# A change to a kernel

A Trainium2 kernel in Tile. Each change is traced through the code before it is run; then its result is given, and at the end why.

## The inputs

From the reference program:

~~~python
D_MODEL = 1024
BATCH = 1
SEQ = 256
DEPTH = 2
EPS = 1e-6
MIX_WIDTH = 512
N_BRANCH = 4
RET_HEADS = 4
RET_DK = MIX_WIDTH // RET_HEADS
RET_DV = MIX_WIDTH // RET_HEADS
RET_CHUNK = 128
ROPE_BASE = 10000.0
CONV_CH = MIX_WIDTH
CONV_WIDTH = 31
GMLP_CH = MIX_WIDTH
GMLP_GROUPS = 4
GMLP_GROUP_CH = GMLP_CH // GMLP_GROUPS
GMLP_CHUNK = 128
SWA_HEADS = 8
SWA_KV_HEADS = 2
SWA_GROUP = SWA_HEADS // SWA_KV_HEADS
SWA_HEAD_DIM = MIX_WIDTH // SWA_HEADS
SWA_WINDOW = 128
SWA_BLOCK = 128
REL_BUCKETS = 32
REL_MAX_DIST = 128
D_FF = ((8 * D_MODEL + 3 * 256 - 1) // (3 * 256)) * 256
RET_COLS = 4 * MIX_WIDTH
CONV_COLS = 2 * CONV_CH
GMLP_COLS = 2 * GMLP_CH
SWA_COLS = (SWA_HEADS + 2 * SWA_KV_HEADS) * SWA_HEAD_DIM
GATE_COLS = N_BRANCH * D_MODEL
IN_COLS = RET_COLS + CONV_COLS + GMLP_COLS + SWA_COLS + GATE_COLS
IN_SPLITS = [RET_COLS, RET_COLS + CONV_COLS, RET_COLS + CONV_COLS + GMLP_COLS,
             RET_COLS + CONV_COLS + GMLP_COLS + SWA_COLS]
~~~

The reference program's inputs, by name, type and shape:

~~~text
x: float32 [1, 256, 1024]
rel_bias: float32 [32, 8]
norm1_g: float32 [2, 1024]
w_in: float32 [2, 1024, 8960]
ret_gn_g: float32 [2, 512]
conv_w: float32 [2, 31, 1, 512]
conv_b: float32 [2, 512]
conv_ln_g: float32 [2, 512]
conv_ln_b: float32 [2, 512]
gmlp_ln_g: float32 [2, 512]
gmlp_ln_b: float32 [2, 512]
gmlp_ws: float32 [2, 4, 128, 128]
gmlp_bs: float32 [2, 4, 128]
swa_q_g: float32 [2, 64]
swa_k_g: float32 [2, 64]
swa_sinks: float32 [2, 8]
w_branch: float32 [2, 4, 512, 1024]
w_out: float32 [2, 1024, 1024]
norm2_g: float32 [2, 1024]
w_ffn_in: float32 [2, 1024, 5632]
w_ffn_out: float32 [2, 2816, 1024]
~~~

## The kernel

This version passes the check below. Parts that the changes do not touch are left out, as marked.

~~~python
import math
from contextlib import ExitStack
import concourse.bass as bass
import concourse.tile as tile
from concourse import mybir
from concourse._compat import with_exitstack
F32 = mybir.dt.float32
BF16 = mybir.dt.bfloat16
F32R = mybir.dt.float32r
AF = mybir.ActivationFunctionType
ALU = mybir.AluOpType
PSUM = bass.MemoryType.PSUM
DRAM = bass.MemoryType.DRAM
P = 128
D = 1024
T = 2
L = 2
W = 512
D_FF = 2816
TAPS = 31
EPS = 1e-6
NEG = -1e30
ROT_Q, ROT_K, RET_V, RET_G = 0, 512, 1024, 1536
CONV_A, CONV_G, GM_U, GM_V = 2048, 2560, 3072, 3584
SWA_Q, SWA_KV, GATES = 4096, 4608, 4864
BRANCHES = (3, 0, 2, 1)
FF_CHUNKS = (512, 512, 512, 512, 512, 256)
UNIT = 2048
LEAD = 96
REL, COPIES = 32, 16
C_QG, C_KG, C_CB, C_LG, C_LB, C_GB, C_SK, C_CW = 0, 1, 2, 6, 10, 14, 18, 26
NCOLS = C_CW + 4 * TAPS
K_COS, K_SIN, K_DEC, K_TRI = 0, 256, 512, 2048
NCONST = 2176
def unit_plan():
    plan = []
    def cols(mat, c0):
        plan.append((mat, 0, c0, 4, 512))
        plan.append((mat, 512, c0, 4, 512))
    cols("w_in", SWA_Q)
    plan.append(("w_in", 0, SWA_KV, 8, 256))
    for c0 in (CONV_A, CONV_G, ROT_Q, ROT_K, RET_V, RET_G, GM_V, GM_U):
        cols("w_in", c0)
    for b in BRANCHES:
        for n in range(2):
            cols("w_in", GATES + b * D + n * 512)
        for n in range(2):
            plan.append((f"w_branch{b}", 0, n * 512, 4, 512))
    for n in range(2):
        cols("w_out", n * 512)
    def ff_in(j):
        for base in (0, D_FF):
            if j == 0:
                cols("w_ffn_in", base)
            else:
                for c in range(0, FF_CHUNKS[j], 256):
                    plan.append(("w_ffn_in", 0, base + j * 512 + c, 8, 256))
    def ff_out(j):
        for r in range(0, FF_CHUNKS[j], 256):
            plan.append(("w_ffn_out", j * 512 + r, 0, 2, 1024))
    ff_in(0)
    for j in range(1, len(FF_CHUNKS)):
# ... lines 63 to 66 left out
PLAN = unit_plan()
NU = len(PLAN)
class Kernel:
    def __init__(self, ctx, tc, a, out):
        self.tc, self.nc, self.a, self.out = tc, tc.nc, a, out
        pool = lambda name, **k: ctx.enter_context(tc.tile_pool(name=name, **k))
# ... lines 73 to 75 left out
        self.hl = pool("hl", bufs=8)
        self.raw = pool("raw", bufs=6)
        self.wk = pool("wk", bufs=10)
        self.b8 = pool("b8", bufs=2)
        self.cp = pool("cp", bufs=1)
        self.sm = pool("sm", bufs=4)
# ... lines 82 to 86 left out
    def pin(self, dma):
        self.tc.keep_in_program_order(dma)
    def fetch(self, i):
        l, u = divmod(i, NU)
        _, _, _, kb, n = PLAN[u]
        halves = []
        for s in range(2):
            h = self.hl.tile([P, UNIT // 2], F32R, tag="h", name="wh")
            lo = self.hl.tile([P, UNIT // 2], F32R, tag="l", name="wl")
            src = self.raw.tile([P, UNIT // 2], F32, tag="raw", name="raw")
            dma = self.nc.sync.dma_start(out=src, in_=self.a["wu"][l, u, s])
            if i < PINNED:
                self.pin(dma)
            halves.append((h, lo, src))
        self.units[i] = (halves, kb, n)
        return halves
    def part(self, h, lo, src):
        nc = self.nc
        nc.scalar.copy(h, src)
        nc.vector.tensor_tensor(out=lo, in0=src, in1=h.bitcast(F32), op=ALU.subtract)
    def ahead(self, upto):
        while self.next_load < min(upto, L * NU):
            for half in self.fetch(self.next_load):
                self.part(*half)
            self.next_load += 1
    def take(self, n):
        i = self.pos
        self.pos += n
        self.ahead(self.pos + LOOK)
        return [self.units.pop(i + k) for k in range(n)]
    def mm(self, ps, act, k, unit, uk, n0, n, start, stop):
        nc = self.nc
        halves, kb, width = unit
        per = kb // 2
        h, lo, _ = halves[uk // per]
        c = (uk % per) * width + n0
        hs, ls = h[:, c : c + n], lo[:, c : c + n]
        xh, xl = act[:, 0, k, :], act[:, 1, k, :]
        nc.tensor.matmul(ps, xh, hs, start=start, stop=False)
        nc.tensor.matmul(ps, xh, ls, start=False, stop=False)
        nc.tensor.matmul(ps, xl, hs, start=False, stop=stop)
    def half(self, ps, act, half, k0, per, n, first=False, last=False):
        h, lo, _ = half
        for p, (a, w) in enumerate(((0, h), (1, h), (0, lo))):
            for i in range(per):
                self.nc.tensor.matmul(
                    ps, act[:, a, k0 + i, :], w[:, i * n : (i + 1) * n],
                    start=first and p == 0 and i == 0, stop=last and p == 2 and i == per - 1,
                )
    def cols(self, act, t, units, ps, k0=0, last=8):
        n = units[0][2]
        k = k0
        for u in units:
            for uk in range(u[1]):
                self.mm(ps[:, :n], act[t], k, u, uk, 0, n, k == 0, k == last - 1)
                k += 1
    def bank(self, pool=None, tag="mid"):
        return (pool or self.mid).tile([P, 512], F32, tag=tag, name=tag)
    def abank(self):
        return self.bank(self.acc, "acc")
    def work(self, name):
        return self.wk.tile([P, 512], F32, tag="wk", name=name)
    def small(self, name, n=10):
        return self.sm.tile([P, n], F32, tag="s" + str(n), name=name, bufs=4)
    def transpose4(self, src):
        ps = self.bank()
        for b in range(4):
            self.nc.tensor.transpose(ps[:, b * P : (b + 1) * P], src[:, b * P : (b + 1) * P], self.ident)
        return ps
    def split(self, dst, k0, src, scale):
        nc = self.nc
        h, lo = dst[:, 0, k0 : k0 + 4, :], dst[:, 1, k0 : k0 + 4, :]
        s = src.rearrange("p (k m) -> p k m", k=4)
        nc.scalar.activation(h, s, AF.Copy, scale=scale)
# ... lines 161 to 166 left out
    def rsqrt(self, out, v):
        n = v.shape[1]
        self.nc.gpsimd.tensor_tensor(out=out, in0=v, in1=self.nhalf[:, :n], op=ALU.pow)
    def y_tile(self):
        return self.yp.tile([P, T, 2, 4, P], F32R, tag="yT", name="yT")
    def mmT(self, ps, unit, uk, c0, k, start, stop):
        nc = self.nc
        halves, kb, width = unit
        per = kb // 2
        h, lo, _ = halves[uk // per]
# ... lines 177 to 184 left out
        )
    def colsT(self, unit, c0):
        ps = self.bank()
        for k in range(8):
            self.mmT(ps, unit, k, c0, k, k == 0, k == 7)
        return ps
    def fold(self, dst, i, ps):
        out = dst.rearrange("p (t b m) -> p t b m", t=T, b=2)[:, :, i, :]
        main, low = (ps[:, n : n + T * P].rearrange("p (t m) -> p t m", t=T) for n in (0, T * P))
        self.nc.scalar.copy(out, low)
        self.nc.vector.tensor_tensor(out=out, in0=main, in1=out, op=ALU.add)
    def norm_sums(self, t, dve=False):
        nc = self.nc
        x = self.x[t]
        ms = self.small("ms")
        junk = [self.work("hn") for _ in range(2)]
        for n in range(2):
            xs = x[:, n * 512 : (n + 1) * 512]
            if dve and n == 1:
                nc.vector.tensor_tensor_reduce(
                    out=junk[n], in0=xs, in1=xs, scale=1.0 / D, scalar=0.0,
                    op0=ALU.mult, op1=ALU.add, accum_out=ms[:, n : n + 1],
                )
            else:
                nc.scalar.activation(junk[n], xs, AF.Square, scale=1.0 / 32.0, accum_out=ms[:, n : n + 1])
        nc.vector.tensor_scalar(
            out=ms[:, 2:3], in0=ms[:, 0:1], scalar1=ms[:, 1:2], scalar2=EPS, op0=ALU.add, op1=ALU.add
        )
        self.rsqrt(ms[:, 3:4], ms[:, 2:3])
        return ms, junk
    def norm_scale(self, t, sums, g):
        ms, hn = sums
        for n in range(2):
            self.nc.vector.scalar_tensor_tensor(
                out=hn[n], in0=self.x[t][:, n * 512 : (n + 1) * 512], scalar=ms[:, 3:4], in1=g[n],
                op0=ALU.mult, op1=ALU.mult,
            )
        return hn
    def norm(self, t):
        hn = self.norm_scale(t, self.norm_sums(t), [self.ng[:, n * 512 : (n + 1) * 512] for n in range(2)])
        def late():
            hT = self.hT[:, t]
            for n in range(2):
                self.split(hT, 4 * n, self.transpose4(hn[n]), 1.0)
            return hT
        return late
    def load_norm(self, l, which):
        g = self.cp.tile([P, D], F32, tag="ng", name="ng")
        self.pin(self.nc.sync.dma_start(out=g, in_=self.a["norms"][l, which : which + 1, :].broadcast_to([P, D])))
        return g
    def setup(self):
        nc, cp, a = self.nc, self.cp, self.a
        self.x = [cp.tile([P, D], F32, name=f"x{t}") for t in range(T)]
        self.hT = self.ht.tile([P, T, 2, 8, P], F32R, name="hT")
        self.ident = cp.tile([P, P], F32, name="ident")
        self.nhalf = self.lead.tile([P, LEAD], F32, name="nhalf")
        self.ones = self.sm.tile([1, P], F32, tag="jk", name="ones", bufs=1)
        nc.gpsimd.memset(self.ones, 1.0)
        nc.gpsimd.memset(self.nhalf, -0.5)
        self.uT = cp.tile([P, 4, TAPS - 1 + T * P], F32, name="uT")
        nc.gpsimd.memset(self.uT[:, :, : TAPS - 1], 0.0)
    def opening(self):
        nc, a, pin = self.nc, self.a, self.pin
        self.setup()
        nc.scalar.dma_start(out=self.ident, in_=a["ident"])
        for n in range(2):
            c = slice(n * 512, (n + 1) * 512)
            pin(nc.sync.dma_start(out=self.x[0][:, c], in_=a["x"][0:P, c]))
        grow = []
        for n in range(2):
            grow.append(self.wk.tile([1, W], F32, tag="wk", name="grow"))
            nc.scalar.dma_start(out=grow[n], in_=a["norms"][0, 0:1, n * 512 : (n + 1) * 512])
        relhot = self.wk.tile([REL + 1, 8 + 384], F32, tag="wk", name="relhot")
        nc.scalar.dma_start(out=relhot, in_=a["relhot"])
        w = [h for i in range(3) for h in self.fetch(i)]
        self.next_load = self.pos = 3
        pin(nc.sync.dma_start(out=self.x[1], in_=a["x"][P : 2 * P]))
        warm = self.wk.tile([P, W], BF16, tag="wk", name="warm")
        wide = self.sm.tile([REL + 1, COPIES, 8], F32, tag="kn", name="wide", bufs=2)
        EN = mybir.EngineType
        with self.tc.manual_schedule(engines={EN.PE, EN.Activation, EN.DVE, EN.Pool}):
            nc.vector.memset(warm, 0.0)
            idle = self.bank()
            def warm_up(n, width=W):
                for _ in range(n):
                    nc.tensor.matmul(idle[:, :width], warm[:, :P], warm[:, :width], start=True, stop=True)
            def high(i, pieces=1):
                h, _, src = w[i]
                for c in range(pieces):
                    s = slice(c * 1024 // pieces, (c + 1) * 1024 // pieces)
                    nc.scalar.copy(h[:, s], src[:, s])
            def low(i, pieces=1):
                h, lo, src = w[i]
                for c in range(pieces):
                    s = slice(c * 1024 // pieces, (c + 1) * 1024 // pieces)
                    nc.vector.tensor_tensor(out=lo[:, s], in0=src[:, s], in1=h[:, s].bitcast(F32), op=ALU.subtract)
            def split_parts(dst, k0, src):
                h, lo = dst[:, 0, k0 : k0 + 4, :], dst[:, 1, k0 : k0 + 4, :]
                v = src.rearrange("p (k m) -> p k m", k=4)
                return (
                    lambda: nc.scalar.copy(h, v),
                    lambda: nc.vector.tensor_tensor(out=lo, in0=v, in1=h.bitcast(F32), op=ALU.subtract),
                )
            warm_up(7)
            gps = [self.abank() for _ in range(2)]
            for n in range(2):
                nc.tensor.matmul(gps[n], self.ones, grow[n], start=True, stop=True)
            warm_up(3)
            ms = self.norm_sums(0, True)
            nc.gpsimd.tensor_copy(
                out=wide, in_=relhot[:, 0:8].unsqueeze(1).broadcast_to([REL + 1, COPIES, 8])
            )
            hn = self.norm_scale(0, ms, gps)
            h0, h1 = (self.hT[:, t] for t in range(T))
            parts = []
            for n in range(2):
                parts.append(split_parts(h0, 4 * n, self.transpose4(hn[n])))
                warm_up(1 + 2 * n, 256)
            parts[0][0]()
            high(0, 2)
            parts[1][0]()
            for i in range(1, 6):
                high(i)
            parts[0][1]()
            low(0, 2)
            low(1)
            parts[1][1]()
            low(2)
            low(3)
            low(4)
            ms = self.norm_sums(1)
            low(5)
            warm_up(2, 256)
            z = [(self.abank(), self.abank())]
            for i in range(4):
                self.half(z[0][0], h0, w[i], 2 * i, 2, 512, i == 0, i == 3)
                if i == 0:
                    rows = self.bank()
                    nc.tensor.matmul(
                        rows[:, :384], wide.rearrange("p c h -> p (c h)"), relhot[:, 8:], start=True, stop=True
                    )
            for i in range(2):
                self.half(z[0][1][:, :256], h0, w[4 + i], 4 * i, 4, 256, i == 0, i == 1)
            hn = self.norm_scale(1, ms, gps)
            parts = []
            for n in range(2):
                parts.append(split_parts(h1, 4 * n, self.transpose4(hn[n])))
                warm_up(1 + n)
            for hi, lo in parts:
                hi()
                lo()
            r = self.work("r8")
            nc.scalar.copy(r[:, :384], rows[:, :384])
            z.append((self.abank(), self.abank()))
            for i in range(4):
                self.half(z[1][0], h1, w[i], 2 * i, 2, 512, i == 0, i == 3)
            for i in range(2):
                self.half(z[1][1][:, :256], h1, w[4 + i], 4 * i, 4, 256, i == 0, i == 1)
        self.ahead(5)
        self.rd = self.dr.tile([P, 384], F32, name="rd")
        pin(nc.sync.dma_start(out=self.rd, in_=r[:, :384]))
        return h0, h1, z
    def bias_table(self):
        self.bias = self.cp.tile([P, 8, 256], F32, name="bias")
        for i in range(P // COPIES):
            skew = bass.AP(
                self.rd.tensor, self.rd.offset + 127 - COPIES * i, ap=[[8 * 384 - 1, COPIES], [384, 8], [1, 256]]
            )
            self.pin(self.nc.sync.dma_start(out=self.bias[COPIES * i : COPIES * (i + 1)], in_=skew))
    def constants(self):
        self.const = self.cp.tile([P, NCONST], F32, name="const")
        self.pin(self.nc.sync.dma_start(out=self.const, in_=self.a["const"]))
    def layer_constants(self, l):
        nc, cp, a = self.nc, self.cp, self.a
        self.col = cp.tile([P, NCOLS], F32, tag="col", name="col")
        self.pin(nc.sync.dma_start(out=self.col, in_=a["cols"][l]))
        self.derived = cp.tile([P, 5], F32, tag="derived", name="derived")
        qk = self.derived[:, 0:1]
        nc.gpsimd.tensor_scalar(
            out=qk, in0=self.col[:, C_QG : C_QG + 1], scalar1=0.125, scalar2=None, op0=ALU.mult
        )
        nc.gpsimd.tensor_tensor(out=qk, in0=qk, in1=self.col[:, C_KG : C_KG + 1], op=ALU.mult)
        nc.gpsimd.tensor_scalar(
            out=self.derived[:, 1:5], in0=self.col[:, C_CB : C_CB + 4], scalar1=2.0, scalar2=None, op0=ALU.mult
        )
    def layer_rows(self, l):
        nc, cp, a = self.nc, self.cp, self.a
        self.rows = cp.tile([P, 3, W], F32, tag="rows", name="rows")
        self.pin(nc.sync.dma_start(out=self.rows, in_=a["rows"][l : l + 1].broadcast_to([P, 3, W])))
        self.ws = cp.tile([P, 4, P], F32, tag="ws", name="ws")
        self.pin(nc.sync.dma_start(out=self.ws, in_=a["wsT"][l]))
        tri = self.const[:, K_TRI : K_TRI + P].unsqueeze(1).broadcast_to([P, 4, P])
        nc.gpsimd.tensor_tensor(out=self.ws, in0=self.ws, in1=tri, op=ALU.mult)
    def swa_qk(self, t, psq, pskv):
        nc = self.nc
        junk = self.work("swsq")
        jk = self.sm.tile([P, P], F32, tag="jk", name="jk", bufs=1)
        ms = self.small("swms")
        nc.scalar.activation(junk, psq, AF.Square, scale=0.125)
        nc.scalar.activation(jk, pskv[:, 0:P], AF.Square, scale=0.125)
        X = mybir.AxisListType.X
        nc.vector.tensor_reduce(out=ms[:, 0:8], in_=junk.rearrange("p (h d) -> p h d", d=64), axis=X, op=ALU.add)
        nc.vector.tensor_reduce(out=ms[:, 8:10], in_=jk.rearrange("p (h d) -> p h d", d=64), axis=X, op=ALU.add)
        nc.vector.tensor_scalar(out=ms, in0=ms, scalar1=EPS, scalar2=None, op0=ALU.add)
        rs = self.small("swrs")
        self.rsqrt(rs, ms)
        qn = self.work("swqn")
        kn = self.sm.tile([P, P], F32, tag="kn", name="kn", bufs=2)
        nc.vector.tensor_tensor(
            out=qn.rearrange("p (j v d) -> p v j d", j=4, v=2),
            in0=psq.rearrange("p (v j d) -> p v j d", v=2, j=4),
            in1=rs[:, 0:8].rearrange("p (v j) -> p v j", v=2).unsqueeze(3).broadcast_to([P, 2, 4, 64]),
            op=ALU.mult,
        )
        nc.vector.tensor_tensor(
            out=kn.rearrange("p (v d) -> p v d", v=2),
            in0=pskv[:, 0:P].rearrange("p (v d) -> p v d", v=2),
            in1=rs[:, 8:10].unsqueeze(2).broadcast_to([P, 2, 64]),
            op=ALU.mult,
        )
        nc.scalar.copy(self.sv[:, t, :], pskv[:, P : 2 * P])
        return qn, kn
    def swa_qkT(self, t, qn, kn):
        nc = self.nc
        pq = self.transpose4(qn)
        pk = self.bank()
        nc.tensor.transpose(pk[:, :P], kn, self.ident)
        qT = self.work("swqT")
        nc.scalar.copy(qT, pq)
        nc.vector.tensor_scalar(
            out=self.skT[:, t * P : (t + 1) * P], in0=pk[:, :P], scalar1=self.derived[:, 0:1], scalar2=None, op0=ALU.mult
        )
        self.sqT[t] = qT
    def swa_soft(self, t):
        nc = self.nc
        nk = P * (t + 1)
        b0 = 256 - nk
        sc = self.b8.tile([P, 8, nk], F32, tag="b8", name="sc")
        mx = self.small("mx", 8)
        qT = self.sqT[t]
        for j0 in (0, 2):
            banks = [self.bank() for _ in range(2)]
            for j in (j0, j0 + 1):
                for v in range(2):
                    r = slice(64 * v, 64 * v + 64)
                    nc.tensor.matmul(
                        banks[v][:, (j - j0) * nk : (j - j0 + 1) * nk],
                        qT[r, j * P : (j + 1) * P], self.skT[r, 0:nk], start=True, stop=True,
                    )
            for j in (j0, j0 + 1):
                for v in range(2):
                    h = 4 * v + j
                    nc.vector.tensor_tensor_reduce(
                        out=sc[:, h, :], in0=banks[v][:, (j - j0) * nk : (j - j0 + 1) * nk],
                        in1=self.bias[:, h, b0:256], scale=1.0, scalar=NEG,
                        op0=ALU.add, op1=ALU.max, accum_out=mx[:, h : h + 1],
                    )
        nm = self.small("nm", 8)
        sk = self.col[:, C_SK : C_SK + 8]
        nc.vector.tensor_tensor(out=mx, in0=mx, in1=sk, op=ALU.max)
        nc.vector.tensor_scalar(out=nm, in0=mx, scalar1=-1.0, scalar2=None, op0=ALU.mult)
        es = self.small("es", 8)
        nc.vector.tensor_tensor(out=es, in0=sk, in1=mx, op=ALU.subtract)
        nc.scalar.activation(es, es, AF.Exp)
        den = self.small("den", 8)
        for h in range(8):
            nc.scalar.activation(
                sc[:, h, :], sc[:, h, :], AF.Exp, bias=nm[:, h : h + 1], accum_out=den[:, h : h + 1]
            )
        nc.vector.tensor_tensor(out=den, in0=den, in1=es, op=ALU.add)
        nc.vector.reciprocal(den, den)
        for h in range(8):
            nc.scalar.activation(sc[:, h, :], sc[:, h, :], AF.Copy, scale=den[:, h : h + 1])
        return sc
    def swa_pT(self, t, sc):
        nc = self.nc
        pT = self.b8.tile([P, t + 1, 8, P], F32, tag="b8", name="pT")
        for kb in range(t + 1):
            for h0 in (0, 4):
                ps = self.bank()
                for h in range(h0, h0 + 4):
                    nc.tensor.transpose(
                        ps[:, (h - h0) * P : (h - h0 + 1) * P], sc[:, h, kb * P : (kb + 1) * P], self.ident
                    )
                nc.scalar.copy(pT[:, kb, h0 : h0 + 4, :], ps.rearrange("p (h m) -> p h m", h=4))
        return pT
    def swa_pv(self, t, pT):
        po = self.bank()
        for kb in range(t + 1):
            for v in range(2):
                r = slice(v * 64, (v + 1) * 64)
                self.nc.tensor.matmul(
                    po[r, :], self.sv[:, kb, r], pT[:, kb, 4 * v : 4 * v + 4, :], start=(kb == 0), stop=(kb == t)
                )
        return po
    def conv_gate(self, psa, psg):
        nc = self.nc
        th = self.work("cvth")
        nc.scalar.activation(th, psg, AF.Tanh, scale=0.5)
        u = self.work("cvu")
        nc.vector.scalar_tensor_tensor(out=u, in0=th, scalar=1.0, in1=psa, op0=ALU.add, op1=ALU.mult)
        return u
    def conv_uT(self, t, u):
        ps = self.transpose4(u)
        o = TAPS - 1 + t * P
        self.nc.scalar.copy(self.uT[:, :, o : o + P], ps.rearrange("p (c m) -> p c m", c=4))
    def conv_taps(self, k0, k1):
        nc = self.nc
        w = self.col[:, C_CW : C_CW + 4 * TAPS].rearrange("p (c k) -> p c k", c=4)
        if k0 == 0:
            self.ca = self.cp.tile([P, 4, T * P], F32, tag="ca", name="ca")
# ... lines 496 to 500 left out
        for k in range(k0, min(k1, TAPS - 1)):
            for c in range(4):
# ... lines 503 to 505 left out
                )
    def layer_stats(self, src, eps, groups=1):
        nc = self.nc
        st = self.small("bst", 6 * groups)
# ... lines 510 to 518 left out
        return mvv, rs[:, groups:]
    def normed(self, dst, src, mvv, rs, groups):
        nc = self.nc
        nb = self.small("nb", groups)
# ... lines 523 to 531 left out
    def conv_norm(self, t):
        nc = self.nc
        ps = self.bank()
        for c in range(4):
            nc.tensor.transpose(ps[:, c * P : (c + 1) * P], self.ca[:, c, t * P : (t + 1) * P], self.ident)
        return (ps, *self.layer_stats(ps, 4.0 * EPS), 1)
    def conv_scale(self, *stats):
        cn = self.work("cvn")
        self.normed(cn, *stats)
        return cn
# ... lines 542 to 551 left out
        nc.scalar.activation(th, z, AF.Tanh, scale=0.5)
        nc.vector.scalar_tensor_tensor(out=z, in0=th, scalar=1.0, in1=z, op0=ALU.add, op1=ALU.mult)
        self.emit_y(1, t, z, 0.5)
    def rotary(self, t, ps):
# ... lines 556 to 569 left out
        return r1
    def ret_gate(self, t, ps):
        nc = self.nc
        th = self.work("rth")
        g = self.work("rg")
        nc.scalar.activation(th, ps, AF.Tanh, scale=0.5)
        nc.vector.scalar_tensor_tensor(out=g, in0=th, scalar=1.0, in1=ps, op0=ALU.add, op1=ALU.mult)
        nc.vector.tensor_tensor(out=g, in0=g, in1=self.rows[:, 0, :], op=ALU.mult)
        self.rg[t] = g
    def ret_scores(self):
        nc = self.nc
        qT, kT = self.rqk[:, 0], self.rqk[:, 1]
        self.rs = self.b8.tile([P, 4, 384], F32, tag="b8", name="rsc")
        for h in range(4):
            ps = self.bank()
            nc.tensor.matmul(ps[:, 0:256], kT[:, h, 0:P], qT[:, h, :], start=True, stop=True)
            nc.tensor.matmul(ps[:, 256:384], kT[:, h, P : 2 * P], qT[:, h, P : 2 * P], start=True, stop=True)
            d = self.const[:, K_DEC + 384 * h : K_DEC + 384 * (h + 1)]
            nc.vector.tensor_tensor(out=self.rs[:, h, :], in0=ps[:, :384], in1=d, op=ALU.mult)
    def ret_out(self, t):
        nc = self.nc
        ps = self.bank()
# ... lines 592 to 600 left out
    def ret_norm(self, t, *stats):
        nc = self.nc
        y = self.work("ry")
        self.normed(y, *stats)
        nc.vector.tensor_tensor(out=y, in0=y, in1=self.rg[t], op=ALU.mult)
        return y
    def gelu2(self, ps, name):
        nc = self.nc
        s, z = self.work(name + "s"), self.work(name)
        nc.scalar.activation(s, ps, AF.Square, scale=math.sqrt(0.044715))
        nc.vector.scalar_tensor_tensor(out=s, in0=s, scalar=1.0, in1=ps, op0=ALU.add, op1=ALU.mult)
        nc.scalar.activation(s, s, AF.Tanh, scale=math.sqrt(2.0 / math.pi))
        nc.vector.scalar_tensor_tensor(out=z, in0=s, scalar=1.0, in1=ps, op0=ALU.add, op1=ALU.mult)
        return z
    def gm_v(self, ps):
        v = self.gelu2(ps, "gv")
        return (v, *self.layer_stats(v, 4.0 * EPS))
# ... lines 618 to 625 left out
    def gm_out(self, t, u):
        nc = self.nc
        ps = self.bank()
# ... lines 629 to 631 left out
        for g in range(4):
# ... lines 633 to 636 left out
            )
    def chunk(self, act, pool=None):
        units = self.take(2)
        ps = [self.abank() for _ in range(T)]
        for i, u in enumerate(units):
            for t in range(T):
                self.cols(act, t, [u], ps[t], 4 * i)
            self.tick()
        return ps
    def spawn(self, gen):
        if next(gen, DONE) is not DONE:
            self.tasks.append(gen)
        return gen
    def tick(self):
        self.tasks = [g for g in self.tasks if next(g, DONE) is not DONE]
    def finish(self, gen):
        for _ in gen:
            pass
    def swa_task(self, t, psq, pskv):
        qk = self.swa_qk(t, psq, pskv)
        yield
        yield
        self.swa_qkT(t, *qk)
        yield
        yield
        sc = self.swa_soft(t)
        yield
        yield
        pT = self.swa_pT(t, sc)
        yield
        self.emit_y(3, t, self.swa_pv(t, pT), 1.0)
    def emit_y(self, b, t, src, scale):
        if b not in self.yt:
            self.yt[b] = self.y_tile()
        self.Y[b, t] = self.yt[b][:, t]
        self.split(self.Y[b, t], 0, src, scale)
    def conv_task(self, pa, pg):
        us = [self.conv_gate(pa[t], pg[t]) for t in range(T)]
        yield
        for t in range(T):
            self.conv_uT(t, us[t])
        yield
        k = 0
        per = TAP_PLAN
        for n in per:
            self.conv_taps(k, k + n)
            k += n
            yield
        st = [self.conv_norm(t) for t in range(T)]
        yield
        cn = [self.conv_scale(*st[t]) for t in range(T)]
        yield
        for t in range(T):
            self.conv_act(t, cn[t])
    def rot_task(self, ps, i):
        rs = [self.rotary(t, ps[t]) for t in range(T)]
        yield
        for t in range(T):
            pt = self.transpose4(rs[t])
            self.nc.scalar.copy(self.rqk[:, i, :, t * P : (t + 1) * P], pt.rearrange("p (h m) -> p h m", h=4))
    def ret_task(self, pg):
        for t in range(T):
            self.ret_gate(t, pg[t])
        yield
        self.ret_scores()
        yield
        st = [self.ret_out(t) for t in range(T)]
        yield
        ys = [self.ret_norm(t, *st[t]) for t in range(T)]
        yield
        yield
        for t in range(T):
            self.emit_y(0, t, self.transpose4(ys[t]), 0.5)
    def gv_task(self, pv):
        st = [self.gm_v(pv[t]) for t in range(T)]
        yield
        for t in range(T):
            self.gm_norm(t, *st[t])
    def gm_task(self, pu):
        us = [self.gelu2(pu[t], "gu") for t in range(T)]
        yield
        for t in range(T):
            self.gm_out(t, us[t])
        yield
        for t in range(T):
            self.emit_y(2, t, self.transpose4(us[t]), 0.5)
    def columns(self, l, h0, h1_late, ready=None):
        nc = self.nc
        self.Y, self.yt, tasks = {}, {}, {}
        self.sv = self.cp.tile([P, T, P], F32, tag="sv", name="sv")
        self.skT = self.cp.tile([P, T * P], F32, tag="skT", name="skT")
        self.sqT = {}
        hT = [h0, h1_late]
        if not ready:
            uq, ukv = self.take(2), self.take(1)
        for t in range(T):
            if ready:
                psq, pskv = ready[t]
            else:
                psq, pskv = self.abank(), self.abank()
                self.cols(hT, t, uq, psq)
                if t == 0:
                    hT[1] = h1_late()
                self.cols(hT, t, ukv, pskv)
            tasks[3, t] = self.spawn(self.swa_task(t, psq, pskv))
            if ready and t == 0:
                self.layer_constants(0)
        if ready:
            self.bias_table()
        pa = self.chunk(hT)
        if ready:
            self.constants()
        pg = self.chunk(hT)
        if ready:
            self.layer_rows(0)
        tasks[1] = self.spawn(self.conv_task(pa, pg))
        pq = self.chunk(hT)
        self.rqk = self.b8.tile([P, 2, 4, T * P], F32, tag="b8", name="rqk")
        tq = self.spawn(self.rot_task(pq, 0))
        pk = self.chunk(hT)
        tk = self.spawn(self.rot_task(pk, 1))
        pv = self.chunk(hT)
        self.rv, self.rg, self.gv = {}, {}, {}
        for t in range(T):
            self.rv[t] = self.work("rv")
            nc.scalar.copy(self.rv[t], pv[t])
        pg = self.chunk(hT)
        tasks[0] = self.spawn(self.ret_task(pg))
        pv = self.chunk(hT)
        tv = self.spawn(self.gv_task(pv))
        pu = self.chunk(hT)
        tasks[2] = self.spawn(self.gm_task(pu))
        need = {3: [tasks[3, 0], tasks[3, 1]], 0: [tasks[0]], 2: [tasks[2]], 1: [tasks[1]]}
        return hT, need
    def gates(self, hT):
        th = {}
        for n in range(2):
            ps = self.chunk(hT)
            for t in range(T):
                th[t, n] = self.work("gth")
                self.nc.scalar.activation(th[t, n], ps[t], AF.Tanh, scale=0.5)
        return th
    def branch_evac(self, i, t, n, ps, th):
        nc = self.nc
        m = self.mix[:, t, n * 512 : (n + 1) * 512]
        if i == 0:
            nc.vector.scalar_tensor_tensor(out=m, in0=th, scalar=1.0, in1=ps, op0=ALU.add, op1=ALU.mult)
        else:
            nc.vector.scalar_tensor_tensor(out=th, in0=th, scalar=1.0, in1=ps, op0=ALU.add, op1=ALU.mult)
            nc.vector.tensor_tensor(out=m, in0=m, in1=th, op=ALU.add)
    def branch(self, i, b, th):
# ... lines 788 to 799 left out
    def mixT(self, t):
        m = self.hT[:, t]
        for n in range(2):
            self.split(m, 4 * n, self.transpose4(self.mix[:, t, n * 512 : (n + 1) * 512]), 0.5)
        self.mT[t] = m
    def residual(self, t, n, ps):
        xs = self.x[t][:, n * 512 : (n + 1) * 512]
        self.nc.vector.tensor_tensor(out=xs, in0=xs, in1=ps, op=ALU.add)
    def project(self):
        units = [self.take(2) for _ in range(2)]
        late = []
        for t in range(T):
            for n in range(2):
                ps = self.abank()
                self.cols(self.mT, t, units[n], ps)
                if t == 0 and n == 0:
                    self.mixT(1)
                self.residual(t, n, ps)
                if t == 1 and n == 0:
                    h0 = late[0]()
            late.append(self.norm(t))
        return h0, late[1]
    def ffn(self, l, h0, h1_late):
        nc = self.nc
        accs, acts = {}, {}
        last = len(FF_CHUNKS) - 1
        hT = [h0, None]
        def gate(j, pg):
            n = FF_CHUNKS[j]
            th = self.work("fth")
# ... lines 830 to 834 left out
        def up(j, th, pu):
            n = FF_CHUNKS[j]
            nc.vector.tensor_tensor(out=th[:, :n], in0=th[:, :n], in1=pu[:, :n], op=ALU.mult)
        def to_act(j, s):
            y = self.y_tile()
            for t in range(T):
                self.split(y[:, t], 0, self.transpose4(s[t]), 0.5)
            acts[j] = [y[:, t] for t in range(T)]
        def gateT(u):
            g, th = self.work("fg"), self.work("fth")
            for i in range(2):
                self.fold(g, i, self.colsT(u, i * P))
            nc.scalar.activation(th, g, AF.Tanh, scale=0.5)
            nc.vector.scalar_tensor_tensor(out=th, in0=th, scalar=1.0, in1=g, op0=ALU.add, op1=ALU.mult)
            return th
# ... lines 850 to 906 left out
        def close(t, ns=(0, 1)):
            for n in ns:
                self.residual(t, n, accs[t, n])
                if l == L - 1:
# ... lines 911 to 913 left out
                    )
            if l + 1 < L and 1 in ns:
                late.append(self.norm(t))
        close(0)
        out_mm(last - 1, ua, (1,))
        h0 = late[0]() if late else None
        for n in range(2):
            out_mm(last, ub, (1,), (n,))
            close(1, (n,))
        return h0, late[1] if late else None
    def run(self):
        self.tasks = []
        self.mT = {}
        h0, h1, ready = self.opening()
        for i in range(3):
            self.units.pop(i)
        for l in range(L):
            hT, need = self.columns(l, h0, h1, ready if l == 0 else None)
            self.ng = self.load_norm(l, 1)
            for i, b in enumerate(BRANCHES):
                th = self.gates(hT)
                for g in need[b]:
                    self.finish(g)
                if i == 0:
                    self.mix = self.b8.tile([P, T, D], F32, tag="b8", name="mix")
                self.branch(i, b, th)
            h0, h1 = self.project()
            h0, h1 = self.ffn(l, h0, h1)
DONE = object()
TAP_PLAN = (1,) * 8 + (0, 1) * 4 + (1,) * 4 + (2,) * 7
LOOK = 2
PINNED = 10
@with_exitstack
def hybrid_trunk(ctx: ExitStack, tc: tile.TileContext, a, out):
    Kernel(ctx, tc, a, out).run()
def shape_constants():
    import numpy as np
    pos = np.arange(T * P, dtype=np.float32)
    inv = (10000.0 ** (-np.arange(64) / 64.0)).astype(np.float32)
    ang = (pos[:, None] * inv[None, :]).astype(np.float64)
    cos, sin = np.cos(ang), np.sin(ang)
    cos2 = np.concatenate([cos, cos], 1).reshape(T, P, P).transpose(1, 0, 2).reshape(P, -1)
    sin2 = np.concatenate([-sin, sin], 1).reshape(T, P, P).transpose(1, 0, 2).reshape(P, -1)
    idx = np.arange(P)
    dec = np.zeros((P, 4, 384))
    for h in range(4):
        gamma = 1.0 - 2.0 ** (-5.0 - h)
        d0 = np.arange(256)[None, :] - idx[:, None]
        full = np.where(d0 >= 0, gamma ** np.maximum(d0, 0), 0.0)
        dec[:, h, :256] = full
# ... lines 964 to 966 left out
    const = np.concatenate([cos2, sin2, dec.reshape(P, -1), tri], 1).astype(np.float32)
# ... lines 968 to 975 left out
    return const, hot, np.eye(P, dtype=np.float32)
def kernel(**inputs):
# ... lines 978 to 983 left out
    for l in range(L):
# ... lines 985 to 987 left out
        mats["w_branch3"] = mats["w_branch3"].reshape(2, 4, 64, D).transpose(1, 0, 2, 3).reshape(W, D)
        for u, (m, r0, c0, kb, n) in enumerate(PLAN):
            blk = mats[m][r0 : r0 + kb * P, c0 : c0 + n]
            wu[l, u] = blk.reshape(2, kb // 2, P, n).transpose(0, 2, 1, 3).reshape(2, P, UNIT // 2)
    cols = np.empty((L, P, NCOLS), f32)
    cols[:, :, C_QG] = np.concatenate([i["swa_q_g"]] * 2, 1)
    cols[:, :, C_KG] = np.concatenate([i["swa_k_g"]] * 2, 1)
    for c, name in ((C_CB, "conv_b"), (C_LG, "conv_ln_g"), (C_LB, "conv_ln_b")):
        cols[:, :, c : c + 4] = i[name].reshape(L, 4, P).transpose(0, 2, 1)
    cols[:, :, C_GB : C_GB + 4] = i["gmlp_bs"].transpose(0, 2, 1)
    cols[:, :, C_SK : C_SK + 8] = i["swa_sinks"][:, None, :]
    cw = i["conv_w"].reshape(L, TAPS, 4, P).transpose(0, 3, 2, 1)
    cols[:, :, C_CW:] = cw.reshape(L, P, 4 * TAPS)
    const, hot, ident = shape_constants()
    arrays = {
        "x": np.ascontiguousarray(i["x"].reshape(T * P, D)),
        "wu": wu,
        "cols": cols,
        "norms": np.ascontiguousarray(np.stack([i["norm1_g"], i["norm2_g"]], 1)),
        "rows": np.ascontiguousarray(np.stack([i["ret_gn_g"], i["gmlp_ln_g"], i["gmlp_ln_b"]], 1)),
        "wsT": np.ascontiguousarray(i["gmlp_ws"].transpose(0, 3, 1, 2)),
        "relhot": np.concatenate([np.concatenate([i["rel_bias"], np.ones((1, 8), f32)], 0), hot], 1),
        "const": const, "ident": ident,
    }
    nc = bacc.Bacc("TRN2", target_bir_lowering=False, num_devices=1)
    aps = {
        k: nc.dram_tensor(k, v.shape, mybir.dt.from_np(v.dtype), kind="ExternalInput").ap() for k, v in arrays.items()
    }
    out = nc.dram_tensor("out", (T * P, D), F32, kind="ExternalOutput").ap()
    with tile.TileContext(nc) as tc:
        hybrid_trunk(tc, aps, out)
    r = run_bass_kernel_spmd(nc, [arrays], core_ids=[0])
    return r.results[0]["out"].reshape(1, T * P, D)
~~~

## The check

Each version is built for the chip and then run in the instruction-level simulator with its race detector on. The run must end, and the outputs must be finite and agree with the reference within bounds. A version can fail by a data race, a semaphore race, a deadlock, NaN or inf, wrong values, a read of memory that it has not written, or a refusal by the build. The simulator fills memory that was never written with NaN and refuses most reads of bytes that still belong to an earlier tile. Tile gives a tile its slot at its first write; tiles of one tag take their slots in the order in which the code first writes them, while other ready work may be reordered; a deadlock over slots is found when the kernel is built.

## Change 1, to the kernel above

~~~diff
--- before.py
+++ after.py
@@ -39,7 +39,7 @@
         plan.append((mat, 512, c0, 4, 512))
     cols("w_in", SWA_Q)
     plan.append(("w_in", 0, SWA_KV, 8, 256))
-    for c0 in (CONV_A, CONV_G, ROT_Q, ROT_K, RET_V, RET_G, GM_V, GM_U):
+    for c0 in (CONV_A, CONV_G, RET_V, RET_G, ROT_Q, ROT_K, GM_V, GM_U):
         cols("w_in", c0)
     for b in BRANCHES:
         for n in range(2):
@@ -236,85 +236,90 @@
         nc, cp, a = self.nc, self.cp, self.a
         self.x = [cp.tile([P, D], F32, name=f"x{t}") for t in range(T)]
         self.hT = self.ht.tile([P, T, 2, 8, P], F32R, name="hT")
-        self.ident = cp.tile([P, P], F32, name="ident")
+        self.first = cp.tile([P, P + 8], F32, name="first")
+        self.ident = self.first[:, :P]
         self.nhalf = self.lead.tile([P, LEAD], F32, name="nhalf")
-        self.ones = self.sm.tile([1, P], F32, tag="jk", name="ones", bufs=1)
-        nc.gpsimd.memset(self.ones, 1.0)
         nc.gpsimd.memset(self.nhalf, -0.5)
         self.uT = cp.tile([P, 4, TAPS - 1 + T * P], F32, name="uT")
         nc.gpsimd.memset(self.uT[:, :, : TAPS - 1], 0.0)
     def opening(self):
         nc, a, pin = self.nc, self.a, self.pin
         self.setup()
-        nc.scalar.dma_start(out=self.ident, in_=a["ident"])
+        nc.scalar.dma_start(out=self.first, in_=a["first"])
         for n in range(2):
             c = slice(n * 512, (n + 1) * 512)
             pin(nc.sync.dma_start(out=self.x[0][:, c], in_=a["x"][0:P, c]))
-        grow = []
-        for n in range(2):
-            grow.append(self.wk.tile([1, W], F32, tag="wk", name="grow"))
-            nc.scalar.dma_start(out=grow[n], in_=a["norms"][0, 0:1, n * 512 : (n + 1) * 512])
         relhot = self.wk.tile([REL + 1, 8 + 384], F32, tag="wk", name="relhot")
         nc.scalar.dma_start(out=relhot, in_=a["relhot"])
         w = [h for i in range(3) for h in self.fetch(i)]
         self.next_load = self.pos = 3
         pin(nc.sync.dma_start(out=self.x[1], in_=a["x"][P : 2 * P]))
-        warm = self.wk.tile([P, W], BF16, tag="wk", name="warm")
+        warm = self.wk.tile([P, 2 * W], BF16, tag="wk", name="warm")
         wide = self.sm.tile([REL + 1, COPIES, 8], F32, tag="kn", name="wide", bufs=2)
-        EN = mybir.EngineType
-        with self.tc.manual_schedule(engines={EN.PE, EN.Activation, EN.DVE, EN.Pool}):
-            nc.vector.memset(warm, 0.0)
+        with self.tc.manual_schedule(engines=ORDERED):
+            nc.vector.memset(warm[:, :W], 0.0)
             idle = self.bank()
-            def warm_up(n, width=W):
+            def warm_up(n, width=W, c=0):
                 for _ in range(n):
-                    nc.tensor.matmul(idle[:, :width], warm[:, :P], warm[:, :width], start=True, stop=True)
-            def high(i, pieces=1):
+                    nc.tensor.matmul(idle[:, :width], warm[:, c : c + P], warm[:, :width], start=True, stop=True)
+            def pieces(n):
+                return [slice(c * 1024 // n, (c + 1) * 1024 // n) for c in range(n)]
+            def high(i, n=1):
                 h, _, src = w[i]
-                for c in range(pieces):
-                    s = slice(c * 1024 // pieces, (c + 1) * 1024 // pieces)
+                for s in pieces(n):
                     nc.scalar.copy(h[:, s], src[:, s])
-            def low(i, pieces=1):
+            def low(i, n=1):
                 h, lo, src = w[i]
-                for c in range(pieces):
-                    s = slice(c * 1024 // pieces, (c + 1) * 1024 // pieces)
+                for s in pieces(n):
                     nc.vector.tensor_tensor(out=lo[:, s], in0=src[:, s], in1=h[:, s].bitcast(F32), op=ALU.subtract)
-            def split_parts(dst, k0, src):
-                h, lo = dst[:, 0, k0 : k0 + 4, :], dst[:, 1, k0 : k0 + 4, :]
-                v = src.rearrange("p (k m) -> p k m", k=4)
+            def scaled(t, ms, hn, n):
+                xs = self.x[t][:, n * 512 : (n + 1) * 512]
+                if n == 0:
+                    nc.scalar.activation(hn[n], xs, AF.Copy, scale=ms[:, 3:4])
+                else:
+                    nc.vector.tensor_scalar(out=hn[n], in0=xs, scalar1=ms[:, 3:4], scalar2=None, op0=ALU.mult)
+            def gained(t, hn, n):
+                ps = self.transpose4(hn[n])
+                dst = self.hT[:, t]
+                gT = self.work("gT")
+                v = gT.rearrange("p (k m) -> p k m", k=4)
+                g = self.first[:, P + 4 * n : P + 4 * n + 4].unsqueeze(2).broadcast_to([P, 4, P])
+                h, lo = (dst[:, i, 4 * n : 4 * n + 4, :] for i in range(2))
                 return (
+                    lambda: nc.vector.tensor_tensor(
+                        out=v, in0=ps.rearrange("p (k m) -> p k m", k=4), in1=g, op=ALU.mult
+                    ),
                     lambda: nc.scalar.copy(h, v),
                     lambda: nc.vector.tensor_tensor(out=lo, in0=v, in1=h.bitcast(F32), op=ALU.subtract),
                 )
-            warm_up(7)
-            gps = [self.abank() for _ in range(2)]
-            for n in range(2):
-                nc.tensor.matmul(gps[n], self.ones, grow[n], start=True, stop=True)
-            warm_up(3)
-            ms = self.norm_sums(0, True)
+            warm_up(11)
+            ms, hn = self.norm_sums(0, True)
+            nc.vector.memset(warm[:, W : W + P], 0.0)
+            warm_up(3, c=W)
             nc.gpsimd.tensor_copy(
                 out=wide, in_=relhot[:, 0:8].unsqueeze(1).broadcast_to([REL + 1, COPIES, 8])
             )
-            hn = self.norm_scale(0, ms, gps)
+            for n in range(2):
+                scaled(0, ms, hn, n)
             h0, h1 = (self.hT[:, t] for t in range(T))
-            parts = []
-            for n in range(2):
-                parts.append(split_parts(h0, 4 * n, self.transpose4(hn[n])))
-                warm_up(1 + 2 * n, 256)
-            parts[0][0]()
-            high(0, 2)
-            parts[1][0]()
-            for i in range(1, 6):
+            a0, a1 = (gained(0, hn, n) for n in range(2))
+            warm_up(4)
+            high(0)
+            for f in (a0[0], a1[0], a0[1]):
+                f()
+            high(1)
+            a1[1]()
+            for i in range(2, 6):
                 high(i)
-            parts[0][1]()
-            low(0, 2)
+            a0[2]()
+            low(0)
             low(1)
-            parts[1][1]()
+            a1[2]()
             low(2)
             low(3)
             low(4)
-            ms = self.norm_sums(1)
+            ms, hn = self.norm_sums(1)
             low(5)
-            warm_up(2, 256)
             z = [(self.abank(), self.abank())]
             for i in range(4):
                 self.half(z[0][0], h0, w[i], 2 * i, 2, 512, i == 0, i == 3)
@@ -325,14 +330,12 @@
                     )
             for i in range(2):
                 self.half(z[0][1][:, :256], h0, w[4 + i], 4 * i, 4, 256, i == 0, i == 1)
-            hn = self.norm_scale(1, ms, gps)
-            parts = []
             for n in range(2):
-                parts.append(split_parts(h1, 4 * n, self.transpose4(hn[n])))
-                warm_up(1 + n)
-            for hi, lo in parts:
-                hi()
-                lo()
+                scaled(1, ms, hn, n)
+            b0, b1 = (gained(1, hn, n) for n in range(2))
+            warm_up(3)
+            for f in (b0[0], b0[1], b1[0], b1[1], b0[2], b1[2]):
+                f()
             r = self.work("r8")
             nc.scalar.copy(r[:, :384], rows[:, :384])
             z.append((self.abank(), self.abank()))
@@ -415,30 +418,29 @@
             out=self.skT[:, t * P : (t + 1) * P], in0=pk[:, :P], scalar1=self.derived[:, 0:1], scalar2=None, op0=ALU.mult
         )
         self.sqT[t] = qT
-    def swa_soft(self, t):
+    def swa_scores(self, t, sc, mx, j0):
         nc = self.nc
         nk = P * (t + 1)
         b0 = 256 - nk
-        sc = self.b8.tile([P, 8, nk], F32, tag="b8", name="sc")
-        mx = self.small("mx", 8)
         qT = self.sqT[t]
-        for j0 in (0, 2):
-            banks = [self.bank() for _ in range(2)]
-            for j in (j0, j0 + 1):
-                for v in range(2):
-                    r = slice(64 * v, 64 * v + 64)
-                    nc.tensor.matmul(
-                        banks[v][:, (j - j0) * nk : (j - j0 + 1) * nk],
-                        qT[r, j * P : (j + 1) * P], self.skT[r, 0:nk], start=True, stop=True,
-                    )
-            for j in (j0, j0 + 1):
-                for v in range(2):
-                    h = 4 * v + j
-                    nc.vector.tensor_tensor_reduce(
-                        out=sc[:, h, :], in0=banks[v][:, (j - j0) * nk : (j - j0 + 1) * nk],
-                        in1=self.bias[:, h, b0:256], scale=1.0, scalar=NEG,
-                        op0=ALU.add, op1=ALU.max, accum_out=mx[:, h : h + 1],
-                    )
+        banks = [self.bank() for _ in range(2)]
+        for j in (j0, j0 + 1):
+            for v in range(2):
+                r = slice(64 * v, 64 * v + 64)
+                nc.tensor.matmul(
+                    banks[v][:, (j - j0) * nk : (j - j0 + 1) * nk],
+                    qT[r, j * P : (j + 1) * P], self.skT[r, 0:nk], start=True, stop=True,
+                )
+        for j in (j0, j0 + 1):
+            for v in range(2):
+                h = 4 * v + j
+                nc.vector.tensor_tensor_reduce(
+                    out=sc[:, h, :], in0=banks[v][:, (j - j0) * nk : (j - j0 + 1) * nk],
+                    in1=self.bias[:, h, b0:256], scale=1.0, scalar=NEG,
+                    op0=ALU.add, op1=ALU.max, accum_out=mx[:, h : h + 1],
+                )
+    def swa_soft(self, sc, mx):
+        nc = self.nc
         nm = self.small("nm", 8)
         sk = self.col[:, C_SK : C_SK + 8]
         nc.vector.tensor_tensor(out=mx, in0=mx, in1=sk, op=ALU.max)
@@ -655,14 +657,23 @@
     def swa_task(self, t, psq, pskv):
         qk = self.swa_qk(t, psq, pskv)
         yield
-        yield
+        for _ in range(t):
+            yield
         self.swa_qkT(t, *qk)
         yield
         yield
-        sc = self.swa_soft(t)
+        sc = self.b8.tile([P, 8, P * (t + 1)], F32, tag="b8", name="sc")
+        mx = self.small("mx", 8)
+        for j0 in (0, 2):
+            self.swa_scores(t, sc, mx, j0)
+            if j0 == 0 and t == 1:
+                yield
+        self.swa_soft(sc, mx)
+        yield
         yield
         yield
         pT = self.swa_pT(t, sc)
+        yield
         yield
         self.emit_y(3, t, self.swa_pv(t, pT), 1.0)
     def emit_y(self, b, t, src, scale):
@@ -694,9 +705,8 @@
         for t in range(T):
             pt = self.transpose4(rs[t])
             self.nc.scalar.copy(self.rqk[:, i, :, t * P : (t + 1) * P], pt.rearrange("p (h m) -> p h m", h=4))
-    def ret_task(self, pg):
-        for t in range(T):
-            self.ret_gate(t, pg[t])
+    def ret_task(self):
+        yield
         yield
         self.ret_scores()
         yield
@@ -750,18 +760,20 @@
         if ready:
             self.layer_rows(0)
         tasks[1] = self.spawn(self.conv_task(pa, pg))
-        pq = self.chunk(hT)
-        self.rqk = self.b8.tile([P, 2, 4, T * P], F32, tag="b8", name="rqk")
-        tq = self.spawn(self.rot_task(pq, 0))
-        pk = self.chunk(hT)
-        tk = self.spawn(self.rot_task(pk, 1))
         pv = self.chunk(hT)
         self.rv, self.rg, self.gv = {}, {}, {}
         for t in range(T):
             self.rv[t] = self.work("rv")
             nc.scalar.copy(self.rv[t], pv[t])
         pg = self.chunk(hT)
-        tasks[0] = self.spawn(self.ret_task(pg))
+        for t in range(T):
+            self.ret_gate(t, pg[t])
+        pq = self.chunk(hT)
+        self.rqk = self.b8.tile([P, 2, 4, T * P], F32, tag="b8", name="rqk")
+        self.spawn(self.rot_task(pq, 0))
+        pk = self.chunk(hT)
+        self.spawn(self.rot_task(pk, 1))
+        tasks[0] = self.spawn(self.ret_task())
         pv = self.chunk(hT)
         tv = self.spawn(self.gv_task(pv))
         pu = self.chunk(hT)
@@ -928,7 +940,8 @@
         for i in range(3):
             self.units.pop(i)
         for l in range(L):
-            hT, need = self.columns(l, h0, h1, ready if l == 0 else None)
+            with self.tc.manual_schedule(engines=ORDERED):
+                hT, need = self.columns(l, h0, h1, ready if l == 0 else None)
             self.ng = self.load_norm(l, 1)
             for i, b in enumerate(BRANCHES):
                 th = self.gates(hT)
@@ -940,6 +953,9 @@
             h0, h1 = self.project()
             h0, h1 = self.ffn(l, h0, h1)
 DONE = object()
+ORDERED = {
+    mybir.EngineType.PE, mybir.EngineType.Activation, mybir.EngineType.DVE, mybir.EngineType.Pool
+}
 TAP_PLAN = (1,) * 8 + (0, 1) * 4 + (1,) * 4 + (2,) * 7
 LOOK = 2
 PINNED = 10
@@ -1007,7 +1023,8 @@
         "rows": np.ascontiguousarray(np.stack([i["ret_gn_g"], i["gmlp_ln_g"], i["gmlp_ln_b"]], 1)),
         "wsT": np.ascontiguousarray(i["gmlp_ws"].transpose(0, 3, 1, 2)),
         "relhot": np.concatenate([np.concatenate([i["rel_bias"], np.ones((1, 8), f32)], 0), hot], 1),
-        "const": const, "ident": ident,
+        "const": const,
+        "first": np.concatenate([ident, i["norm1_g"][0].reshape(8, P).T], 1),
     }
     nc = bacc.Bacc("TRN2", target_bir_lowering=False, num_devices=1)
     aps = {
~~~

### Trace

1. The hunks, in order.
 - `unit_plan`: RET_V and RET_G columns move ahead of ROT_Q and ROT_K.
 - `setup`: `first` [128,136] replaces `ident`; `ones` (tag jk) goes.
 - `opening`: `grow` and `gps` go. `warm` becomes [P, 1024] BF16. `scaled` and `gained` replace `norm_scale` and `split_parts`, with a new `gT` in tag wk. Warm-up counts change.
 - `swa_soft` is split into `swa_scores` and `swa_soft`.
 - `swa_task` gets other yields.
 - `ret_task` drops its gate calls and starts with two yields.
 - `columns` reorders the ret and rot chunks.
 - `run`: the whole of `columns` goes under `manual_schedule(engines=ORDERED)`, with PE, Activation, DVE and Pool in it.
 - `kernel`: `first` is packed on the host.

2. Plan order against use. The new plan after SWA is CONV_A, CONV_G, RET_V, RET_G, ROT_Q, ROT_K, GM_V, GM_U. `columns` takes pa, pg, pv (rv), pg (ret_gate), pq, pk, pv (gv), pu. The two lists match, and `wu` is filled from the same PLAN.

3. `first`. The host concatenates ident [128,128] with `norm1_g[0].reshape(8, P).T` [128,8], giving [128,136], which is the tile's shape. Column P+4n+k holds g[(4n+k)*128+p]. After `transpose4`, partition p of block k is channel (4n+k)*128+p, so the gain falls on the right channel. Is the gain applied exactly once? `scaled` multiplies by ms[:,3:4] only, so yes.

4. Operands in `gained`. The DVE multiply has one PSUM input and one SBUF input with a broadcast, and both start at partition 0. A VectorE instruction may take one tensor from PSUM, by the Trainium skill's PSUM page. `scaled` uses a [P,1] scale on ScalarE, which that engine accepts.

5. `warm` bytes: 2*512*2 = 2048, the same as a [P,512] F32 slot. The reads of `warm[:, W:W+P]` follow its memset. `idle` reads columns 0..511, set by the first memset.

6. Mid banks in the opening. `idle`, `rows` and the two transposes of b0 and b1 are live together, which is 4. The replaced code also held `idle`, `rows` and two transposes before its evacuations, on an ordered PE, so 4 banks exist. Acc: z takes 4, and the old code held gps(2) plus the first pair of z (2). This closes.

7. Ticks in layer 0. Each chunk ticks twice. swa t=0: qkT at tick 1, scores and soft at 3, pT at 6, emit at 8. swa t=1: qkT at 2, first scores at 4, second scores and soft at 5, pT at 8, emit at 10. rot 0 writes `rqk` at tick 11 and rot 1 at 13. ret_scores runs at 14 and ret_out at 15. So `rqk` is complete before it is read, and rg and rv are set earlier.

8. b8 with 2 slots, in order. At tick 6 sc0 and sc1 are held and pT0 wants a slot on ACT. Can PE free sc0 while ACT waits? The eight transposes need only two mid banks, and no ACT instruction behind the copy, so sc0 is released. At tick 8 task 0's pv frees pT0 before pT1 is written. `rqk` at 11 comes after emit 1 at tick 10. At 14, `rqk` and `rsc` make two. This closes.

9. Weight slots under the new ordering. `hl` has bufs=8 for tag h, and each unit has two halves, so four units fit. Layer 0: `ahead(5)` loads units 3 and 4, and all readers of units 0 to 2 precede it in program order. `take(2)` with pos 5 calls `ahead(7)`: units 3, 4, 5, 6 are live, which is 8 halves. Each later chunk likewise holds four units. Layer 0 closes.

10. Layer 1. `ready` is None, so `uq, ukv = self.take(2), self.take(1)` runs before any of its matmuls. Every `take` in layer 0 leaves `next_load` at pos+2, so columns begins with pos = NU and units NU, NU+1 loaded. `take(2)` makes pos NU+2 and loads NU+2 and NU+3: 8 halves. `take(1)` makes pos NU+3 and calls `ahead(NU+5)`, which loads NU+4: halves 9 and 10 of tag h.

11. Who writes half 9, and what frees a slot for it? The writer is `nc.scalar.copy(h, src)` in `part`, on Activation. All eight slots hold NU..NU+3, none consumed at this point of the program. Their earliest release is that of NU or NU+1 (`uq`). `self.cols(hT, t, uq, psq)` reads these at t=0 and again at t=1, so the release needs the t=1 matmuls on PE. The remaining live units, NU+2 (`ukv`) and NU+3 (first chunk), have still later last readers.

12. What do the t=1 matmuls need? `hT[1] = h1_late()` lies between them and the take. It is `late` of `norm(1)`: `self.split(hT, 4 * n, self.transpose4(hn[n]), 1.0)`. The printed line of `split` is `nc.scalar.activation(h, s, AF.Copy, scale=scale)`, again on Activation, and later in program order than the copy of step 11.

13. Could Activation run the split first? In the code before the change, `columns` was outside `manual_schedule`, so the ready split could pass the blocked copy. Now the region lists Activation, so its order is the program's. The cycle is: ACT copy of NU+4 half 0 waits for an h slot; the slot waits for PE matmuls of t=1 on `uq`; those wait for the ACT split in `h1_late`; the split stands behind the copy. The hidden lines of `split` do not alter this, since its first ACT write is printed. Hidden `take` calls in ffn cannot either, because in layer 0 `ahead` never loads less than pos+LOOK.

14. The rest. The wk count in layer 0 stays within ten on the printed lines: at tick 14, rv 2, rg 2 and four from the gelu. Helpers such as `rotary` and `conv_taps` are partly hidden and cannot be counted fully. Nothing there is certain.

15. Weighing. Numerics, shapes and layer 0 ordering hold on the printed lines. The h slots in layer 1 form a cycle that depends on no timing, since the fixed order on Activation closes it. The forecast is a deadlock over slots, reported while the kernel is built, before any simulation.

Verdict before the run: it deadlocks (chance of passing: 4 in 100).

### Result

The version deadlocked.

~~~text
DeadlockException: Deadlock detected!
Tile wh_4414 (needed by I-4422, InstTensorCopy from kernel.py::105) is waiting for a slot of tag 'h' of pool 'hl' (bufs=8); all of that tag's slots are held by wh_4254, wh_4258, wh_4266, wh_4270, wh_4390, wh_4394, wh_4402, wh_4406.
Tile raw_4666 (needed by I-4667, InstDMACopy from kernel.py::97) is waiting for a slot of tag 'raw' (without tag= or offset=, a tile's tag is its name) of pool 'raw' (bufs=6); all of that tag's slots are held by raw_4416, raw_4420, raw_4572, raw_4576, raw_4584, raw_4588.
If the tiles on a line above must be live at the same time, raise bufs= for their tag or give some of them another tag.
  line 1034, in kernel: with tile.TileContext(nc) as tc:
~~~

## Trying a fix

Steps 10 to 13 found it: wh_4414 is the ninth `h` half, its I-4422 copy stands before `h1_late`'s split on Activation, and wh_4254 to wh_4406 fill bufs=8. A repair must issue that split before `take(1)`; moving that call keeps both regions ordered.

~~~diff
--- before.py
+++ after.py
@@ -739,5 +739,5 @@
         hT = [h0, h1_late]
         if not ready:
-            uq, ukv = self.take(2), self.take(1)
+            uq = self.take(2)
         for t in range(T):
             if ready:
@@ -748,4 +748,5 @@
                 if t == 0:
                     hT[1] = h1_late()
+                    ukv = self.take(1)
                 self.cols(hT, t, ukv, pskv)
             tasks[3, t] = self.spawn(self.swa_task(t, psq, pskv))
~~~

The copies for NU+4 now stand behind the split. They still wait for the t=1 matmuls on `uq`, but those need only `hT[1]`, loaded weights and accumulator banks, none written later on Activation. The order on PE is unchanged, and the next chunk holds four units. Layer 1 was never simulated, so a wk or PSUM slot cycle further on, or a fault in the run, may have been hidden; the left-out helpers keep some doubt. Chance of passing: 80 in 100.

The patched version passed the check.

The pass confirms that with the split ahead of the load of NU+4 the build ends and the outputs agree; the patched version was not run on a chip. "A repair must issue that split before `take(1)`" is too strong: enough slots for both `h` and `l`, or a later load of NU+4, would also open the cycle. The patch cures the fault. With eight slots the copies for NU+4 could not run before the split in any case, because the slot's release needs it, so no early copy is given up; both regions stay ordered.

## Why change 1 failed

A fixed engine order deadlocks when a write that waits for a slot stands ahead of work, on the same engine, that the slot's release needs. Before the change, `columns` stood outside such a region, so the ready split could pass the blocked copy. That the listed engines keep program order is read from the name `ORDERED` and borne out by the failure and the repair; the slot at first write is the stated rule.

On a chip. The build stops while the instructions are being ordered, so no program exists and nothing reaches a chip.

The trace in hindsight. The forecast was right, and steps 10 to 13 decided it. The trace did not foresee the `raw` line, likely a consequence: its six slots match three units whose copies are stuck behind the first. The pass of the patched version settles for the simulator the doubts on `gained`, banks, `b8` slots and tick order in steps 4 to 8. Step 14 rested partly on left-out lines for the `wk` count; that pass also shows no fatal shortage there. Step 14 also set the four gelu tiles at tick 14, but `gv_task` is spawned only after that tick. Step 12 used only the printed first write of the partly left-out `split`.

To carry over. When a region is put under a fixed engine order, check each write on a listed engine that may wait for a slot, prefetches among them: count the tag's slots at that point in every layer, and see whether the instructions that free a slot depend, directly or through other engines, on later work of the same engine.
